# A change to a kernel

A Trainium2 kernel in raw Bass. Each change is traced through the code before it is run; then its result is given, and at the end why.

## The inputs

From the reference program:

~~~python
D_MODEL = 2048
BATCH = 1
SEQ = 256
DEPTH = 2
CHUNK = 64
N_MIXERS = 2
Q_BLOCK = 128
MLA_HEADS = 16
QK_NOPE = 128
QK_ROPE = 64
V_HEAD = 128
Q_LORA = 512
KV_LORA = 512
ROPE_THETA = 10000.0
MLA_QK = QK_NOPE + QK_ROPE
MLA_WIDTH = MLA_HEADS * V_HEAD
MLA_IN = Q_LORA + KV_LORA + QK_ROPE + MLA_WIDTH
ML_HEADS = 8
ML_QK = 128
ML_V = 256
ML_QK_WIDTH = ML_HEADS * ML_QK
ML_WIDTH = ML_HEADS * ML_V
CONV_W = 4
ML_IN = 2 * ML_QK_WIDTH + 2 * ML_WIDTH + 2 * ML_HEADS + ML_WIDTH
ALPHA = (2 * DEPTH) ** 0.25
BETA = (8 * DEPTH) ** -0.25
EPS = 1e-6
DEPTH_2 = 1
HEAD_DIM = 128
N_HEADS_A = D_MODEL // 256
N_KV_A = max(1, N_HEADS_A // 4)
N_HEADS_B = D_MODEL // 256
GRID_W = 64
NA_ROWS = 8
NA_COLS = 16
ROPE_AXIS_DIM = HEAD_DIM // 2
D_FF = -(-(8 * D_MODEL) // (3 * 256)) * 256
NORM_EPS = 1e-6
D_IN = sum(IN_SPLITS)
_drawn_inputs = setup_inputs
def setup_inputs(seed=0):
    out = dict(first_inputs(seed))
    for name, value in second_inputs(seed + 1).items():
        if name != "x":
            out[name + "_2"] = value
    return out
def setup_inputs(seed=0):
    import zlib
    import numpy as np
    out = dict(_drawn_inputs(seed))
    spreads = {}
    factors = {'mla_q_norm': 8.0,
     'mla_kv_norm': 8.0,
     'ml_conv_b': 8.0,
     'ml_head_norm': 8.0,
     'b_ada_2': 3.21,
     'norm1_w_2': 8.0,
     'q_norm_w_2': 8.0,
     'k_norm_w_2': 8.0,
     'nat_rpb_2': 8.0,
     'norm2_w_2': 3.644}
    for name, (base, spread) in spreads.items():
        noise = np.random.default_rng([zlib.crc32(name.encode()), seed]).standard_normal(out[name].shape)
        drawn = base * np.exp(spread * noise) if base else spread * noise
        out[name] = __import__('jax').numpy.asarray(drawn.astype(out[name].dtype))
    for name, factor in factors.items():
        out[name] = (out[name] * factor).astype(out[name].dtype)
    return out
~~~

## The kernel

This version passes the check below. Parts that the changes do not touch are left out, as marked.

~~~python
from contextlib import ExitStack
import concourse.bass as bass
from concourse import mybir
import numpy as np
ALU = mybir.AluOpType
ACT = mybir.ActivationFunctionType
AX_X = mybir.AxisListType.X
F32 = mybir.dt.float32
F32R = mybir.dt.float32r
I32 = mybir.dt.int32
P = 128
SEQ = 256
TOK = SEQ // P
D = 2048
KD = D // P
COLS = 1024
HALF = 512
# ... lines 18 to 20 left out
MLA_H, NOPE, ROPE, LORA = 16, 128, 64, 512
MLA_SCALE = float(NOPE + ROPE) ** -0.5
ALPHA = 4.0 ** 0.25
ML_H, ML_QK, ML_V = 8, 128, 256
# ... lines 25 to 30 left out
D_FF = 5632
KF = D_FF // P
FFN_PASSES = D_FF // HALF
PACK = {}
for _name, _n in (("q_norm", 4), ("kv_norm", 4), ("ln_w0", 16), ("ln_b0", 16), ("head_norm", 16), ("conv_w", 64),
                  ("conv_b", 16), ("norm1", 16), ("norm2", 16), ("c", 16)):
    PACK[_name] = (sum(n for _, n in PACK.values()), _n)
# ... lines 38 to 44 stand in the diff
B_Z = B_C + 16
B_QR = B_Z + 16
# ... lines 47 to 61 left out
B_FFN = B_WO + 32
B_DOWN = B_FFN + 16 * FFN_PASSES
# ... lines 64 to 88 left out
LAST_BLOCK = {"c": B_Z, "z1": B_QR, "qr": B_QN, "qn0": B_QN + 4, "qn1": B_KN, "kn0": B_KN + 4, "kn1": B_V,
              "v0": B_V + 4, "v1": B_Z0, "z0": B_MO, "mo0": B_MO + 16, "mo1": B_CONV, "mlq": B_CONV + 16,
              "mlk": B_VOZ, "lo0": B_LO + 16, "lo1": B_QA, "qa": B_KVA, "kva": B_QB, "qb": B_KB, "kb": B_VB,
              "vb": B_MERGE, "wo0": B_WO + 16, "wo1": B_FFN, "down0": B_DOWN + KF, "down1": B_DOWN + 2 * KF}
for _n, _name in enumerate(("mv0", "mv1", "mo_0", "mo_1", "mz0", "mz1")):
# ... lines 94 to 97 left out
for _p in range(FFN_PASSES):
    LAST_BLOCK[f"ffn{_p}"] = B_FFN + 16 * (_p + 1)
BANKS_BEFORE = {_name: 4 * _n for _n, _name in enumerate(
    ("cT", "x1Ta", "x1Tb", "yTa", "yTb", "hTa", "hTb", "mTa", "mTb", "h2Ta", "h2Tb"))}
TURN_COUNT = {}
# ... lines 103 to 110 stand in the diff
    ADA_BESIDE[f"ffn{_p}"] = 8
CASTS = {}
# ... lines 113 to 136 left out
def two_block_kernel(nc, positions, x, xT, pack, const, gate_b, qk_norm, rpbT, mla_w_in, mla_w_qb, mla_w_kvb,
# ... lines 138 to 141 left out
    with ExitStack() as ctx:
        def at(name, kb, shape, dt=F32):
            return nc.alloc_sbuf_tensor_at(name, shape, dt, offset=BASE + int(kb * K))
# ... lines 145 to 153 left out
        acc_g = at("acc_g", 104, [P, D])
# ... lines 155 to 164 left out
        z_tok = at("z_tok", 152, [P, TOK, D])
# ... lines 166 to 179 left out
        qkT = at("qkT", 144, [P, ML_H, 2, SEQ])
        h_tok = at("h_tok", 144, [P, ML_H, TOK, ML_V])
        mv = at("mv", 160, [P, TOK, ML_H, ML_V + 1])
        conv_tmp = at("conv_tmp", 177, [P, 8, SEQ])
# ... lines 184 to 194 stand in the diff
        ybH = at("ybH", 152, [P, N_A, SEQ], F32R)
        kbT = at("kbT", 160, [P, N_A, SEQ])
# ... lines 197 to 205 left out
        merged = sig_a
        FH = at("FH", 112, [P, KF, SEQ], F32R)
# ... lines 208 to 218 stand in the diff
        A_col = at("A_col", 206.1875, [P, 16])
        st = at("st", 206.25, [P, TOK, 4, 6])
# ... lines 221 to 239 left out
        sin_t = at("sin_t", 108.5, [P, TOK, 32])
        pos_i = at("pos_i", 108.75, [P, TOK], I32)
# ... lines 242 to 248 stand in the diff
        gF = at("gF", 132, [8, SEQ])
        gM = at("gM", 133, [8, SEQ])
        causal = at("causal", 134, [P, SEQ])
        G_col = at("G_col", 135, [P, TOK, ML_H])
        E_col = at("E_col", 135.0625, [P, TOK, ML_H])
# ... lines 254 to 262 left out
        ps = ctx.enter_context(nc.psum_tensor("ps", [P, 8 * HALF], F32))
# ... lines 264 to 274 left out
        ada_used = sem("ada_used")
# ... lines 276 to 279 left out
        def ev(name):
            if name not in events:
                events[name] = sem("e_" + name)
            return events[name]
# ... lines 284 to 318 left out
        def landed(n, j):
            two = max(0, min(n + 1, B_DOWN) - B_FFN)
            two = (two + RING - 1 - j) // RING if two > 0 else 0
            return 16 * (n // RING + 1 + two)
        def acc_part(u):
            vec, part = u // 4, (u % 4) * HALF
# ... lines 325 to 327 left out
        flat = "p a b -> p (a b)"
# ... lines 329 to 340 left out
        def _(sp):
            def rows(w, k):
                return w[bass.ds(k * P, P), :] if not isinstance(k, int) else w[k * P:(k + 1) * P, :]
            def stream(n0, nb, source):
                first = 0
                if n0 == 0:
                    for j in range(RING):
                        dst, src = source(j, j)
                        if j == 0:
                            sp.dma_start(dst[:, HALF:COLS], src[:, HALF:COLS]).then_inc(w_landed[j], 16)
                        else:
                            sp.dma_start(dst, src).then_inc(w_landed[j], 16)
# ... lines 353 to 355 left out
                    for j in range(RING, nb):
                        if j % RING == 0:
                            load_x(j // RING + 1)
                        dst, src = source(j, j % RING)
                        sp.wait_ge(lo_ready, j - RING + 1)
                        sp.dma_start(dst, src).then_inc(w_landed[j % RING], 16)
                    return
                with sp.Fori(first, nb // RING) as g:
                    for j in range(RING):
                        dst, src = source(RING * g + j, j)
                        sp.wait_ge(lo_ready, n0 + RING * g + j - RING + 1)
                        sp.dma_start(dst, src).then_inc(w_landed[j], 16)
# ... lines 368 to 393 left out
            def load(name, dst, src):
                sp.dma_start(dst, src).then_inc(ev(name), 16)
# ... lines 396 to 420 left out
            def cst(name):
                o, n = CONST[name]
                return const[:, o:o + n]
# ... lines 424 to 471 left out
            for c in range(2):
                for q in range(c, 2):
                    cols_ = slice(q * COLS + c * HALF, q * COLS + (c + 1) * HALF)
                    sp.wait_ge(ev(f"result{q}"), 2 + c - q)
                    sp.dma_start(out[0, P:2 * P, cols_], X[:, 1, cols_]).then_inc(ev("stored"), 16)
            sp.wait_ge(ev("stored"), 96)
        @block.gpsimd
        def _(pool):
            def load(name, dst, src):
                pool.dma_start(dst, src).then_inc(ev(name), 16)
            def cst(name, p0=0, p1=P):
                o, n = CONST[name]
                return const[p0:p1, o:o + n]
            def bcast(dst, row):
                return dst, row.partition_broadcast(P)
            def ada_units(u0, u1):
                def four(u, g, wait):
                    for j in range(RING):
                        if wait:
                            pool.wait_ge(ada_used, 16 * u + (RING * g + (j - RING + 1)))
# ... lines 492 to 508 left out
            load("pack", pk[:, :], pack)
            load("ident", ident[:, :], cst("ident"))
            load("pos", pos_i[:, :], positions)
            load("inv_freq", inv_freq[:, :], cst("inv_freq"))
            init_acc(acc_s[:, :, :].rearrange(flat), 0, 2 * D, 8)
            for half in range(2):
                load("gate_bias", gate_bias[32 * half:32 * half + 8, :], gate_b[8 * half:8 * half + 8, :])
            pool.wait_ge(block_done, 8)
            load("small1", small_raw[:, :, :],
# ... lines 518 to 522 left out
            for half in range(2):
                load("small2", small_raw[:, :, 32 * half:32 * half + 8],
                     ml_w_in[0][:, 6144 + 8 * half:6152 + 8 * half].rearrange("(k p) n -> p k n", p=P))
            init_acc(acc_g[:, :], 2 * D, D, 12)
# ... lines 527 to 532 stand in the diff
                     rpbT[:, :, 5 - half:5 - half + REL_R])
                for end, r0 in enumerate((0, PAD_ROWS + REL_C)):
                    load("padded", padded[half, r0:r0 + PAD_ROWS, :].rearrange("j c -> (j c)")
                         .rearrange("(p n) -> p n", p=32), cst("zeros", 64 * half + 32 * end, 64 * half + 32 * end + 32))
# ... lines 537 to 540 left out
            init_acc(acc_s[:, :, :].rearrange(flat), 3 * D, 2 * D, 20)
            pool.wait_ge(ev("padded"), 96)
            for qc in range(GRID_W):
                src = bass.AP(padded.tensor, padded.offset + (GRID_W - 1 - qc) * row,
                              [[(2 * GRID_W - 1) * row, 2], [1, GRID_W * row]])
                load("bias", na_bias[qc::GRID_W, :, :, :].rearrange("p c h i -> p (c h i)"), src)
            ada_units(12, 20)
            pool.wait_ge(*complete("mTa"))
            init_acc(acc_g[:, :], 5 * D, D, 24)
            ada_units(20, N_UNITS)
            pool.wait_ge(*complete("ffn10"))
            load("final_row", *bcast(final_row[:, :], final_w))
        @block.scalar
        def _(act):
# ... lines 555 to 559 left out
            def hi_block(n, j, count):
                act.wait_ge(w_landed[j], count)
                if not isinstance(n, int) or n >= RING:
                    act.wait_ge(block_done, n - RING + 1)
                nc.scalar.copy(hi[:, j, :], raw[:, j, :]).then_inc(hi_ready, 1)
# ... lines 565 to 598 left out
            def whole(name, dst, scale=1.0, width=4 * HALF):
                g = turn(name)
                src = ps[:, g:g + width]
                (nc.scalar.mul(dst, src, scale) if scale != 1.0 else nc.scalar.copy(dst, src)) \
                    .then_inc(freed_sem["act"], 1)
            def operand_part(names, part, event, gain, shift, after_second=lambda: None, after_fourth=lambda: None):
                name = names[part]
                g = grp(name)
                for k in range(8):
                    kk = 8 * part + k
# ... lines 609 to 616 left out
                    ins = nc.scalar.activation(tmp[:, (kk % 4) * SEQ:(kk % 4 + 1) * SEQ],
                                               ps[:, g + k * SEQ:g + (k + 1) * SEQ], ACT.Identity,
# ... lines 619 to 624 stand in the diff
                    nc.scalar.activation(scratch(tok, q), X[:, tok, q * COLS:(q + 1) * COLS], ACT.Square,
                                         accum_out=ss[:, 2 * q + tok:2 * q + tok + 1]).then_inc(ev("x_squares"), 1)
            def rms_tile(n, squares):
                act.wait_ge(ev("x_squares"), squares)
                act.wait_ge(ev("rms"), n)
                for q in range(2):
                    c = slice(q * COLS, (q + 1) * COLS)
                    nc.scalar.mul(h_norm[:, 0, c], X[:, 0, c], ry[:, 0:1]).then_inc(ev("h_norm0"), 1)
            def x_hi(q):
                act.wait_ge(ev(f"xT{q}"), 16)
                nc.scalar.copy(XH[:, x_part(q), :], xT_raw[:, x_part(q), :]).then_inc(ev("x_hi"), 1)
# ... lines 636 to 638 left out
            nc.scalar.copy(hi[:, 0, 0:HALF], raw[:, 0, 0:HALF]).then_inc(ev("hi0_half"), 1)
            act.wait_ge(w_landed[0], 16)
            nc.scalar.copy(hi[:, 0, HALF:COLS], raw[:, 0, HALF:COLS]).then_inc(hi_ready, 1)
# ... lines 642 to 645 left out
            def inputs_before(b):
                if b % RING == 0:
                    x_hi(b // RING + 1)
                if b == 15:
                    act.wait_ge(ev("small1"), 16)
                    nc.scalar.copy(small_parts[:, :, 0, :], small_raw[:, :, :]).then_inc(ev("small_hi"), 1)
# ... lines 652 to 664 left out
            def key_rope_before(b):
                if b == 9:
                    act.wait_ge(*complete("kr"))
                    nc.scalar.copy(krf[:, :], ps[:, grp("kr"):grp("kr") + SEQ]).then_inc(freed_sem["act"], 1)
# ... lines 669 to 709 left out
            def mla_copy(h):
# ... lines 711 to 713 left out
                nc.scalar.copy(probT[:, :], ps[:, mla_turned:mla_turned + 3 * P]).then_inc(A1["copied"], 1)
            def mla_hi(h):
                act.wait_ge(A1["backed"], h + 1)
                nc.scalar.copy(YH[:, mla_head(h), :], ps[:, mla_back:mla_back + SEQ]).then_inc(A1["hi"], 1)
# ... lines 718 to 720 left out
            for k in range(24):
# ... lines 722 to 725 left out
                if k == 7:
                    act.wait_ge(*half_of("z0"))
                    nc.scalar.copy(z_tok[:, 0, 0:COLS], T("z0", 0)).then_inc(ev("z0_freed0"), 1)
                if k == 8:
                    act.wait_ge(*complete("z0"))
                    nc.scalar.copy(z_tok[:, 1, 0:COLS], T("z0", 1)).then_inc(freed_sem["act"], 1)
# ... lines 732 to 737 left out
                if k == 9:
                    act.wait_ge(ev("z0_freed0"), 1)
                    act.wait_ge(freed_sem["act"], FREED["z0"][1])
# ... lines 741 to 761 left out
            nc.scalar.copy(mods[:, 0, :], columns("ada1a", 0)).then_inc(freed_sem["act"], 1)
# ... lines 763 to 782 left out
            turn("mlq")
            rest_blocks(B_CONV + 16, 4, 16, conv_before(0))
            act.wait_ge(ev("small2"), 32)
            nc.scalar.copy(small_parts[:, :, 0, :], small_raw[:, :, :]).then_inc(ev("small_hi"), 1)
            first4(B_VOZ)
            turn("mlk")
# ... lines 789 to 794 left out
            link(nc.scalar.activation(ge[:, :], ge[:, :], ACT.Exp))
            nc.scalar.activation(ge[:, :], ge[:, :], ACT.Ln, bias=1.0).then_inc(ev("log1p"), 1)
            v_out("mv0", 0)
# ... lines 798 to 805 stand in the diff
            first4(B_VOZ + 48)
            each_tok("mo_0", lambda t: oz[:, t, 0:COLS], ACT.Sigmoid)
            rest(B_VOZ + 48, 16)
            first4(B_VOZ + 64)
            each_tok("mo_1", lambda t: oz[:, t, COLS:], ACT.Sigmoid)
# ... lines 811 to 846 left out
            nc.scalar.mul(scale0[:, :], ident[:, :], ry[:, 0:1]).then_inc(ev("scale0"), 1)
            fourth(B_QA)
            square_root(4, 1)
            def row_copy(q):
                cols_ = slice(q * COLS, (q + 1) * COLS)
                nc.scalar.copy(X[:, 0, cols_], ps[:, row0_at(q):row0_at(q) + COLS]).then_inc(ev("row_copied"), 1)
# ... lines 853 to 862 left out
            for q in range(2):
                cols_ = slice(q * COLS, (q + 1) * COLS)
                act.wait_ge(ev("x2_rows"), 1 + q)
                nc.scalar.activation(h_norm[:, 1, cols_], X[:, 1, cols_], ACT.Square,
# ... lines 867 to 878 left out
            operand_part(("hTa", "hTb"), 1, "h_full", *modulated)
            rest_blocks(B_QA, 8, 16)
# ... lines 881 to 886 stand in the diff
            first4(B_KB)
            whole("qb", qbT[:, :, :].rearrange(flat), HD_SCALE)
            rest(B_KB, 16)
            first4(B_VB)
            whole("kb", kbT[:, :, :].rearrange(flat))
            def turned_before(b):
                if b == 11:
                    whole("g1", g_row[:, :])
                if b == 13:
                    whole("qaT", qaT[:, :, :].rearrange(flat), HD_SCALE)
                if b == 15:
                    whole("kaT", kaT[:, :, :].rearrange(flat), width=2 * SEQ)
# ... lines 899 to 902 left out
            def blk_exps(p):
# ... lines 904 to 917 left out
                if p >= 2:
# ... lines 919 to 921 left out
                    nc.scalar.copy(H[:, hh, :], ps[:, value_slot:value_slot + SEQ]).then_inc(A3["hi"], 1)
            def gate_half(name, tok, dst):
                if tok == 0:
                    act.wait_ge(*half_of(name))
                    nc.scalar.copy(dst[:, 0, :], T(name, 0)).then_inc(ev(name + "_freed0"), 1)
                else:
                    act.wait_ge(*complete(name))
                    nc.scalar.copy(dst[:, 1, :], T(name, 1)).then_inc(freed_sem["act"], 1)
# ... lines 930 to 986 left out
            def ffn_hi(p):
                act.wait_ge(ev("ffn_turned"), p + 1)
                g = grp(f"ffn{p}")
                nc.scalar.copy(FH[:, 4 * p:4 * p + 4, :].rearrange(flat), ps[:, g:g + COLS]) \
# ... lines 991 to 994 left out
            for p in range(FFN_PASSES):
                n0 = B_FFN + 16 * (p + 1)
                first4(n0)
# ... lines 998 to 1003 stand in the diff
                    rest(n0, 16, g0=2)
            whole("g2", g2_row[:, :])
# ... lines 1006 to 1014 left out
            def result(tok, cols_):
                nc.scalar.mul(X[:, tok, cols_], X[:, tok, cols_], ry[:, tok:tok + 1]).then_inc(ev("result0"), 1)
# ... lines 1017 to 1033 left out
        def _(dve):
# ... lines 1035 to 1047 left out
            def ada_block(u, k):
# ... lines 1049 to 1052 left out
                else:
                    dve.wait_ge(ada_used, m)
                dve.wait_ge(ada_landed[m % RING], 16 * (m // RING + 1))
                nc.vector.scalar_tensor_tensor(out=acc, in0=ada_raw[:, m % RING, :], scalar=c_act[:, k:k + 1], in1=acc,
                                               op0=ALU.mult, op1=ALU.add).then_inc(ada_used, 1)
# ... lines 1058 to 1070 left out
            def rest_blocks(n0, b0, b1, nb, name=None, hooks=(), before=lambda b: None, beside=None):
                name, start = beside or (name, 0)
                nb -= start
                count = ADA_BESIDE.get(name, 0)
# ... lines 1075 to 1183 left out
            def split_operand(part, event, n0, first_lo=False):
                for k, n in ((0, 1), (1, 1), (2, 2), (4, 2), (6, 2)) if part == 0 else ((k, 2) for k in range(8, 16, 2)):
# ... lines 1186 to 1191 left out
                    nc.vector.tensor_tensor(l, src, h.bitcast(F32), ALU.subtract).then_inc(tile_split, 1)
                    if first_lo and k == 0:
                        lo_block(n0, 0)
            nc.vector.memset(ones[:, :], 1.0).then_inc(ev("ones"), 1)
            def x_lo(q):
                dve.wait_ge(ev("x_hi"), q + 1)
                nc.vector.tensor_tensor(XL[:, x_part(q), :], xT_raw[:, x_part(q), :],
                                        XH[:, x_part(q), :].bitcast(F32), ALU.subtract).then_inc(ev("x_lo"), 1)
            x_lo(0)
            dve.wait_ge(ev("hi0_half"), 1)
            nc.vector.tensor_tensor(lo[:, 0, 0:HALF], raw[:, 0, 0:HALF], hi[:, 0, 0:HALF].bitcast(F32),
                                    ALU.subtract).then_inc(ev("lo0_half"), 1)
            dve.wait_ge(hi_ready, 1)
            nc.vector.tensor_tensor(lo[:, 0, HALF:COLS], raw[:, 0, HALF:COLS], hi[:, 0, HALF:COLS].bitcast(F32),
                                    ALU.subtract).then_inc(lo_ready, 1)
# ... lines 1207 to 1244 left out
            def key_lo():
                dve.wait_ge(ev("small_hi"), 1)
                nc.vector.tensor_tensor(small_parts[:, :, 1, :], small_raw[:, :, :],
                                        small_parts[:, :, 0, :].bitcast(F32), ALU.subtract).then_inc(ev("small_lo"), 1)
            def fold_table():
                dve.wait_ge(ev("ident"), 16)
# ... lines 1251 to 1330 left out
            def mla_gated(h):
                after(inverse[h])
                dve.wait_ge(A1["summed"], h + 1)
                if h == 0:
                    dve.wait_ge(freed_sem["act"], FREED["z1"][1])
# ... lines 1336 to 1347 left out
            def mla_lo(h):
                dve.wait_ge(A1["hi"], h + 1)
                hd = mla_head(h)
                nc.vector.tensor_tensor(YL[:, hd, :], ps[:, mla_back:mla_back + SEQ], YH[:, hd, :].bitcast(F32),
                                        ALU.subtract).then_inc(A1["lo"], 1)
# ... lines 1353 to 1456 left out
            nc.vector.tensor_tensor(small_parts[:, :, 1, 0:40], small_raw[:, :, 0:40],
                                    small_parts[:, :, 0, 0:40].bitcast(F32), ALU.subtract).then_inc(ev("small_lo"), 1)
            first4(B_VOZ)
            turn("mlk")
            for tok in range(TOK):
                mark(nc.vector.memset(mv[:, tok, :, ML_V:ML_V + 1], 1.0))
            rest_blocks(B_VOZ, 4, 16, 16, "mv0", before=conv_before(1))
# ... lines 1464 to 1470 left out
            link(nc.vector.tensor_scalar(ge[:, :], gf[:, :], -1.0, None, ALU.mult))
            nc.vector.tensor_tensor(ge[:, :], ge[:, :], gf[:, :], ALU.min).then_inc(ev("neg_abs"), 1)
# ... lines 1473 to 1475 left out
            link(nc.vector.scalar_tensor_tensor(out=gf[:, :], in0=gf[:, :], scalar=0.0, in1=ge[:, :], op0=ALU.min,
                                                op1=ALU.subtract))
            link(nc.vector.tensor_tensor_scan(gF[:, :], gM[:, :], gf[:, :], 0.0, ALU.mult, ALU.add))
            link(nc.vector.tensor_tensor(gi[:, :], gi[:, :], gF[:, :], ALU.subtract))
# ... lines 1480 to 1493 stand in the diff
            first4(B_VOZ + 64)
            def gate_z(name, q):
# ... lines 1496 to 1502 left out
            def decay_argument(h):
                b = 4 * HALF
                if h == 0:
                    dve.wait_ge(M2["prep"], 1)
                    mark(nc.vector.tensor_copy(G_col[:, :, :].rearrange(flat), ps[:, 6 * HALF:6 * HALF + 16]))
                    nc.vector.tensor_copy(E_col[:, :, :].rearrange(flat), ps[:, 6 * HALF + 16:6 * HALF + 32]) \
# ... lines 1509 to 1569 left out
            def split_y(name, k0, ks):
                for k in ks:
# ... lines 1572 to 1576 left out
                    nc.vector.scalar_tensor_tensor(out=XL[:, k0 + k, :], in0=ps[:, o:o + SEQ],
                                                   scalar=col("head_norm", k0 + k),
                                                   in1=XH[:, k0 + k, :].bitcast(F32), op0=ALU.mult, op1=ALU.subtract) \
# ... lines 1580 to 1585 left out
            rest_blocks(B_LO, 4, 6, 16, "lo0")
            gate_z("mz1", 1)
            norm_factors(8)
            rest_blocks(B_LO, 6, 7, 16, "lo0")
            gated(8, 8)
            rest_blocks(B_LO, 7, 9, 16, "lo0")
            split_y("yTb", 8, range(4))
            rest_blocks(B_LO, 9, 10, 16, "lo0")
            split_y("yTb", 8, range(4, 8))
# ... lines 1595 to 1600 stand in the diff
                    mark(nc.vector.tensor_copy(mods[:, 0, :], columns(name, 0)))
                o = PACK[norm][0]
                free(nc.vector.scalar_tensor_tensor(out=A_col[:, :], in0=columns(name, int(shift)), scalar=1.0,
                                                    in1=pk[:, o:o + 16], op0=ALU.add, op1=ALU.mult))
            rest_blocks(B_LO + 16, 7, 16, 16, "lo1")
            def rms_token(tok, n_squares, src, by_sqrt=False):
                dve.wait_ge(ev("x_squares"), n_squares)
                if src is None:
                    src = ss[:, 4 + tok:5 + tok]
                    link(nc.vector.tensor_tensor(src, ss[:, tok:tok + 1], ss[:, 2 + tok:3 + tok], ALU.add))
                if by_sqrt:
                    root_start(1.0 / D, src, tok)
                else:
                    rsqrt(1, 1.0 / D, src, ev("rms"), at=tok)
            def normalise_second(halves):
                for half in halves:
                    cols_ = slice(half * COLS, (half + 1) * COLS)
                    nc.vector.tensor_scalar(h_norm[:, 1, cols_], X[:, 1, cols_], ry[:, 1:2], None, ALU.mult) \
# ... lines 1619 to 1627 left out
            def x2_rows(tok):
                for q in range(2):
                    cols_ = slice(q * COLS, (q + 1) * COLS)
                    dve.wait_ge(ev(f"x2_weighted{tok}"), q + 1)
                    nc.vector.scalar_tensor_tensor(out=X[:, tok, cols_], in0=X[:, tok, cols_],
                                                   scalar=ry[:, tok:tok + 1], in1=row_b[:, cols_], op0=ALU.mult,
                                                   op1=ALU.add).then_inc(ev("x2_rows"), 1)
            last_residual("lo1", 0)
            dve.wait_ge(ev("rows1"), 64)
            x2_weighted(0, 3, "row_root")
            last_residual("lo1", 1)
# ... lines 1639 to 1650 left out
            rest_blocks(B_QA, 4, 8, 16)
            split_operand(1, "h_full", B_QA)
# ... lines 1653 to 1658 stand in the diff
                def squares():
                    link(nc.vector.tensor_tensor(sq, x, x, ALU.mult))
                    link(nc.vector.tensor_reduce(ss[:, 0:heads], sq, AX_X, ALU.add))
                def scale():
                    rsqrt(heads, 1.0 / HD, ss[:, 0:heads])
                    link(nc.vector.tensor_tensor(x, x, ry[:, 0:heads].unsqueeze(2).broadcast_to([P, heads, HD]),
                                                 ALU.mult))
                def gain():
                    link(nc.vector.tensor_tensor(x, x, qkn[:, which, :].unsqueeze(1).broadcast_to([P, heads, HD]),
# ... lines 1668 to 1670 left out
            def rope_heads(x, heads, tok, event):
                v = x.rearrange("p h (i two) -> p h i two", two=2)
# ... lines 1673 to 1677 left out
                c, s = (tab[:, tok, :].unsqueeze(1).broadcast_to([P, heads, HD // 2]) for tab in (cos2, sin2))
# ... lines 1679 to 1735 left out
            def blk_lo(h):
                H, L, hh = blk_head(h)
                dve.wait_ge(A3["hi"], h + 1)
                nc.vector.tensor_tensor(L[:, hh, :], ps[:, value_slot:value_slot + SEQ],
                                        H[:, hh, :].bitcast(F32), ALU.subtract).then_inc(A3["lo"], 1)
# ... lines 1741 to 1825 left out
            dve.wait_ge(freed_sem["act"], FREED["g1"][1])
# ... lines 1827 to 1845 left out
            def ffn_lo(p):
                g = grp(f"ffn{p}")
                dve.wait_ge(ev("ffn_hi"), p + 1)
                nc.vector.tensor_tensor(FL[:, 4 * p:4 * p + 4, :].rearrange(flat), ps[:, g:g + COLS],
                                        FH[:, 4 * p:4 * p + 4, :].rearrange(flat).bitcast(F32),
                                        ALU.subtract).then_inc(product_done, 1)
# ... lines 1852 to 1854 left out
            for p in range(FFN_PASSES):
                n0 = B_FFN + 16 * (p + 1)
                nb = 16 if p < FFN_PASSES - 1 else KF
                first4(n0)
# ... lines 1859 to 1864 stand in the diff
                    rest(n0, nb, g0=2)
            first4(B_DOWN + KF)
            dve.wait_ge(freed_sem["act"], FREED["g2"][1])
# ... lines 1868 to 1880 left out
            def last_quarter(c):
                dve.wait_ge(*(complete("down1") if c else three_of("down1")))
                cols_ = slice(COLS + c * HALF, COLS + (c + 1) * HALF)
# ... lines 1884 to 1886 left out
                nc.vector.tensor_tensor(X[:, 1, cols_], X[:, 1, cols_], t, ALU.add).then_inc(ev("x4"), 1)
# ... lines 1888 to 1896 left out
            for c in range(2):
                cols_ = slice(COLS + c * HALF, COLS + (c + 1) * HALF)
# ... lines 1899 to 1902 left out
        def _(pe):
            mm = nc.tensor.matmul
# ... lines 1905 to 1988 left out
            def small_linear(name, n, count):
                g = start(name)
                pe.wait_ge(ev("small_lo"), count)
# ... lines 1992 to 2025 left out
            def first_block(g, b):
                for c in range(2):
                    for w, xs in ((hi, (XH, XL)), (lo, (XH,))):
                        if b == 0 and c == 0:
                            pe.wait_ge(ev("hi0_half" if w is hi else "lo0_half"), 1)
                        else:
                            pe.wait_ge(hi_ready if w is hi else lo_ready, b + 1)
                        for x in xs:
                            pe.wait_ge(ev("x_hi" if x is XH else "x_lo"), 1)
# ... lines 2035 to 2040 left out
            pe.wait_ge(ev("ones"), 1)
# ... lines 2042 to 2073 left out
            def mla_scores(h):
# ... lines 2075 to 2080 left out
                for blk, (o, nk) in enumerate(MLA_UNITS):
                    t = slice(blk * P, (blk + 1) * P)
                    dst = ps[:, mla_score + o:mla_score + o + nk]
                    mm(dst, qT[:, hd, t], kT[:, hd, 0:nk], start=(blk == 0), stop=False, skip_group_check=True)
                    ins = mm(dst, qrT[:, hd // 2, t], krT[:, hd % 2, 0:nk], start=False, stop=True,
                             skip_group_check=True)
# ... lines 2087 to 2132 left out
            def out_part(b, tok):
# ... lines 2134 to 2138 left out
                if b == 0 and tok == 1:
                    pe.wait_ge(freed_sem["act"], FREED["z0"][1])
# ... lines 2141 to 2167 left out
            def ada_columns(name, vecs, units):
                g = start(name)
                pe.wait_ge(ada_used, 16 * units)
# ... lines 2171 to 2181 left out
            unread(grp("mlq"), 1)
            turn_first("x1Ta", X, x1_ready, first_token)
            turn_first("x1Ta", X, x1_ready, second_token)
            unread(grp("mlq"), 2)
            x1_tiles = chunks_ready("x1Ta")
            feature_major("mlq", B_CONV, 16, XH, XL, x1_tiles, blocks=(0, 5), hi_first=True)
# ... lines 2188 to 2190 left out
            feature_major("mlq", B_CONV, 16, XH, XL, x1_tiles, blocks=(5, 16))
            feature_major("mlk", B_CONV + 16, 16, XH, XL)
            token_major("mv0", B_VOZ, 16, XH, XL, then=lambda b: small_linear("gates", 40, 2) if b == 13 else None)
            for n, name in enumerate(("mv1", "mo_0", "mo_1")):
                token_major(name, B_VOZ + 16 * (n + 1), 16, XH, XL)
            def prepare_heads():
                pe.wait_ge(freed_sem["act"], FREED["mo_1"][1])
                pe.wait_ge(ev("exp_m"), 1)
                for n, src in enumerate((gi, gF)):
                    for tok in range(TOK):
# ... lines 2201 to 2213 stand in the diff
                b = 5 * HALF
                kk, qq = qkT[:, h, 1, :], qkT[:, h, 0, :]
                mm(ps[:, b:b + SEQ], kk[:, 0:P], qq, start=True, stop=True, skip_group_check=True)
                mm(ps[:, b + SEQ:b + SEQ + P], kk[:, P:SEQ], qq[:, P:SEQ], start=True, stop=True,
                   skip_group_check=True).then_inc(M2["st"], 1)
            def head_values(h):
                pe.wait_ge(M2["w"], h + 1)
                d = decay[:, h % 2, :]
                for tok in range(TOK):
# ... lines 2223 to 2228 left out
                    for n, (w, s) in enumerate(parts):
                        ins = mm(ps[:, b:b + ML_V + 1], w, mv[:, s, h, :], start=(n == 0),
# ... lines 2231 to 2237 stand in the diff
                    head_values(b // 4)
                    if b // 4 + 1 < ML_H:
                        head_scores(b // 4 + 1)
            token_major("mz0", B_VOZ + 64, 16, XH, XL, then=heads_after)
            token_major("mz1", B_VOZ + 80, 16, XH, XL, then=lambda b: heads_after(16 + b),
                        first_free=(ev("mz0_first"), 1))
            pe.wait_ge(M2["w"], ML_H)
# ... lines 2245 to 2247 left out
            token_major("lo0", B_LO, 16, XH, XL, y_tiles, blocks=(0, 1), first_free=(ev("mz1_first"), 1))
            transposes("yTa", operand_tiles(oz, 0)[8:], {0: (M2["h"], 15), 4: (M2["h"], 16)})
            token_major("lo0", B_LO, 16, XH, XL, y_tiles, blocks=(1, 7))
            pe.wait_ge(M2["y"], 16)
# ... lines 2252 to 2263 stand in the diff
            for n in range(4):
                if n == 0:
                    pe.wait_ge(ev("x2_weighted0"), 1)
                if n == 2:
                    pe.wait_ge(freed_sem["dve"], FREED["lo1"][1])
                o = row0_at(n // 2) + n % 2 * HALF
                mm(ps[:, o:o + HALF], ident[:, :], row_b[:, n * HALF:(n + 1) * HALF], start=True, stop=False,
                   skip_group_check=True)
            for n in range(4):
# ... lines 2273 to 2276 left out
                ins = mm(ps[:, o:o + HALF], scale0[:, :], X[:, 0, n * HALF:(n + 1) * HALF], start=False, stop=True,
                         skip_group_check=True)
# ... lines 2279 to 2292 left out
            token_major("kva", B_KVA, 8, XH, XL, per_block=2)
            feature_major("qb", B_QB, 16, XH, XL)
# ... lines 2295 to 2301 stand in the diff
                                       for tok in range(TOK)])
                if b == 11:
# ... lines 2304 to 2307 left out
            def blk_head_step(p):
                if p == 0:
                    pe.wait_ge(freed_sem["act"], FREED["vb"][1])
                if p < 2 * N_A:
                    if p:
                        pe.wait_ge(A3["exped"], 2 * p)
                    for i in (2 * p, 2 * p + 1):
                        h, t = p % N_A, slice(i % 2 * P, (i % 2 + 1) * P)
                        q, k = (qbT[:, h, t], kbT[:, h, :]) if p < N_A else (qaT[:, h, t], kaT[:, h // (N_A // N_KV), :])
                        o = score_slot(i)
                        mm(ps[:, o:o + SEQ], q, k, start=True, stop=True, skip_group_check=True) \
                            .then_inc(A3["scored"], 1)
                if 2 <= p:
# ... lines 2321 to 2325 left out
                    for t in range(TOK):
                        v = vb_tok[:, t, h * HD:(h + 1) * HD] if h < N_A \
                            else kva_tok[:, t, N_KV + (h - N_A) // (N_A // N_KV), :]
                        ins = mm(ps[:, o:o + SEQ], v, probT2[:, t, :], start=(t == 0), stop=(t == TOK - 1),
                                 skip_group_check=True)
# ... lines 2331 to 2388 left out
            def turn_product(p):
                pe.wait_ge(ev("ffn_product"), p + 1)
                g = grp(f"ffn{p}")
                for f in range(4):
                    for tok in range(TOK):
                        o = g + f * SEQ + tok * P
                        ins = nc.tensor.transpose(ps[:, o:o + P], tmp[:, tok * HALF + f * P:tok * HALF + (f + 1) * P],
                                                  ident[:, :])
# ... lines 2397 to 2405 left out
            for p in range(1, FFN_PASSES):
                token_major(f"ffn{p}", B_FFN + 16 * p, 16, XH, XL, then=product_before(p))
            def down0_after(b):
# ... lines 2409 to 2415 stand in the diff
    c = np.zeros((P, N_CONST), np.float32)
    def put(name, value, rows=P):
        o, n = CONST[name]
        c[:rows, o:o + n] = np.asarray(value, np.float32).reshape(rows, n)
    put("ident", np.eye(P))
    put("inv_freq", np.tile(10000.0 ** (-np.arange(0, ROPE, 2) / ROPE), (P, 1)))
    p, t = np.arange(P)[:, None], np.arange(SEQ)[None]
    put("causal", np.where(p <= t, 0.0, NEG))
    qc, kc = (np.arange(P) % GRID_W)[:, None], np.arange(GRID_W)[None]
    start = np.clip(qc - NA_COLS // 2, 0, GRID_W - NA_COLS)
    put("window", np.where((kc >= start) & (kc < start + NA_COLS), 0.0, NEG))
    inv = (np.float32(10000.0) ** (-np.arange(0, HD // 2, 2, dtype=np.float32) / (HD // 2))).astype(np.float32)
    tok = np.arange(SEQ)
    ang = np.concatenate([(tok // GRID_W).astype(np.float32)[:, None] * inv,
# ... lines 2430 to 2435 stand in the diff
    import concourse.bacc as _bacc
    from concourse.bass_utils import run_bass_kernel_spmd as _run
    i = {n: np.asarray(a) for n, a in inputs.items()}
# ... lines 2439 to 2444 left out
    args = {
        "positions": i["positions"].reshape(TOK, P).T, "x": i["x"], "xT": i["x"][0].T,
        "pack": np.concatenate([pack[n] for n in PACK], axis=1), "const": shape_constants(),
        "gate_b": i["ml_gate_b"].reshape(2 * ML_H, 1),
        "qk_norm": np.concatenate([i["q_norm_w_2"], i["k_norm_w_2"]], axis=0),
# ... lines 2450 to 2468 left out
~~~

## The check

Each version is built for the chip and then run in the instruction-level simulator with its race detector on. The run must end, and the outputs must be finite and agree with the reference within bounds. A version can fail by a data race, a semaphore race, a deadlock, NaN or inf, wrong values, a read of memory that it has not written, or a refusal by the build. The simulator fills memory that was never written with NaN and refuses most reads of bytes that still belong to an earlier tile.

## Change 1, to the kernel above

~~~diff
--- before.py
+++ after.py
@@ -38,7 +38,7 @@
 N_PACK = sum(n for _, n in PACK.values())
 CONST = {}
 for _name, _n in (("ident", 128), ("inv_freq", 32), ("causal", 256), ("window", 64), ("zeros", PAD_ROWS * N_A * REL_R // 32),
-                  ("cos", 128), ("sin", 128)):
+                  ("cos", 128), ("sin", 128), ("select", 1024)):
     CONST[_name] = (sum(n for _, n in CONST.values()), _n)
 N_CONST = sum(n for _, n in CONST.values())
 B_C = 0
@@ -103,8 +103,8 @@
 for _name in GROUP:
     if _name not in LAST_BLOCK and _name not in BANKS_BEFORE:
         TURN_COUNT[_name] = len(TURN_COUNT) + 1
-ADA_BESIDE = {"z1": 16, "kv": 12, "z0": 16, "mo0": 16, "mo1": 14, "mlq": 0, "mlk": 4, "mv0": 16, "mv1": 20, "mo_0": 20,
-              "mo_1": 20, "mz0": 6, "mz1": 6, "lo0": 8, "lo1": 10,
+ADA_BESIDE = {"z1": 20, "kv": 12, "z0": 16, "mo0": 16, "mo1": 14, "mlq": 0, "mlk": 4, "mv0": 16, "mv1": 17, "mo_0": 17,
+              "mo_1": 18, "mz0": 8, "mz1": 8, "lo0": 8, "lo1": 10,
               "qa": 8, "kb": 12, "vb": 16, "ga0": 12, "ga1": 12, "gb0": 12, "gb1": 16, "oa0": 6, "ob0": 6, "oa1": 6,
               "ob1": 6, "wo0": 12, "wo1": 12}
 for _p in range(1, 9):
@@ -184,11 +184,13 @@
         oz = at("oz", 176.5, [P, TOK, D])
         z_tmp = at("z_tmp", 136, [P, TOK, COLS])
         decay = at("decay", 192.5, [P, 2, 384])
-        select = at("select", 195.5, [P, ML_H, P], F32R)
+        select = at("select", 195.5, [8, ML_H, P])
         h_norm = at("h_norm", 160, [P, TOK, D])
         qa_tok = at("qa_tok", 128, [P, TOK, N_A, HD])
         yaL = at("yaL", 128, [P, N_A, SEQ], F32R)
         g_row = at("g_row", 136, [P, D])
+        gate1_hi = at("gate1_hi", 136, [P, D], F32R)
+        gate_lo = at("gate_lo", 104, [P, D], F32R)
         qaT = at("qaT", 144, [P, N_A, SEQ])
         yaH = at("yaH", 144, [P, N_A, SEQ], F32R)
         qbT = at("qbT", 152, [P, N_A, SEQ])
@@ -208,11 +210,13 @@
         FL = at("FL", 156, [P, KF, SEQ], F32R)
         xsq = at("xsq", 64, [P, 2 * TOK, COLS])
         g2_row = at("g2_row", 96, [P, D])
+        gate2_hi = at("gate2_hi", 96, [P, D], F32R)
         final_row = at("final_row", 56, [P, D])
         last_x = at("last_x", 48, [P, COLS])
         tmp = at("tmp", 200, [P, COLS])
         ident = at("ident", 204, [P, P])
         ones = at("ones", 204.5, [P, P])
+        ones_r = at("ones_r", 204.5, [P, P], F32R)
         pk = at("pk", 205, [P, N_PACK])
         c_act = at("c_act", 206, [P, 16])
         mods = at("mods", 206.0625, [P, 2, 16])
@@ -242,7 +246,6 @@
         pos_f = at("pos_f", 108.78125, [P, TOK])
         inv_freq = at("inv_freq", 108.8125, [P, 32])
         gate_bias = at("gate_bias", 207.375, [64, 1])
-        ge_parts = at("ge_parts", 128, [P, SEQ], F32R)
         gi = at("gi", 129, [8, SEQ])
         gf = at("gf", 130, [8, SEQ])
         ge = at("ge", 131, [8, SEQ])
@@ -527,6 +530,7 @@
             ada_units(5, 6)
             pool.wait_ge(*complete("gates"))
             load("causal", causal[:, :], cst("causal"))
+            load("select", select[:, :, :].rearrange(flat), cst("select", 0, 8))
             row = N_A * REL_R
             for half in range(2):
                 load("padded", padded[half, PAD_ROWS:PAD_ROWS + REL_C, :].rearrange("j (h i) -> j h i", h=N_A),
@@ -619,6 +623,11 @@
                                                scale=gain(kk), bias=shift(kk))
                     if kk % 2 or kk == 0:
                         ins.then_inc(ev(event), 1)
+            def gate_hi(dst, units):
+                act.wait_ge(ada_used, 16 * units)
+                for q in range(2):
+                    cols_ = slice(q * COLS, (q + 1) * COLS)
+                    nc.scalar.copy(dst[:, cols_], acc_g[:, cols_]).then_inc(ev("gate_hi"), 1)
             def half_squares(q, event, scratch, toks=range(TOK)):
                 for tok in toks:
                     act.wait_ge(ev(event), 2 * q + tok + 1)
@@ -798,8 +807,6 @@
             rest(B_VOZ + 16, 16)
             act.wait_ge(ev("stabiliser"), 1)
             nc.scalar.activation(gF[:, :], gF[:, :], ACT.Exp, scale=-1.0).then_inc(ev("exp_m"), 1)
-            act.wait_ge(ev("ge_zero"), 1)
-            nc.scalar.copy(ge_parts[0:8, :], ge[:, :]).then_inc(ev("ge_hi"), 1)
             first4(B_VOZ + 32)
             v_out("mv1", 1)
             rest(B_VOZ + 32, 16)
@@ -881,6 +888,7 @@
             first4(B_KVA)
             each_tok("qa", lambda t: qa_tok[:, t].rearrange(flat))
             rest(B_KVA, 8)
+            gate_hi(gate1_hi, 12)
             first4(B_QB)
             each_tok("kva", lambda t: kva_tok[:, t].rearrange(flat), width=HALF)
             rest(B_QB, 16)
@@ -998,6 +1006,8 @@
                 ffn_silu(p)
                 rest_blocks(n0, 4, 8)
                 ffn_hi(p)
+                if p == FFN_PASSES - 2:
+                    gate_hi(gate2_hi, 24)
                 if p < FFN_PASSES - 1:
                     rest_blocks(n0, 8, 16)
                 else:
@@ -1480,14 +1490,8 @@
             link(nc.vector.tensor_tensor_scan(gM[:, :], gi[:, :], gi[:, :], 0.0, ALU.max, ALU.max))
             mark(nc.vector.tensor_scalar(ge[:, :], gM[:, :], -1.0, None, ALU.mult))
             nc.vector.tensor_tensor(gF[:, :], gF[:, :], gM[:, :], ALU.add).then_inc(ev("stabiliser"), 1)
-            nc.vector.memset(ge_parts[:, :].bitcast(F32), 0.0).then_inc(ev("ge_zero"), 1)
             rest(B_VOZ + 16, 16, "mv1")
             first4(B_VOZ + 32)
-            dve.wait_ge(ev("ge_hi"), 1)
-            nc.vector.tensor_tensor(ge_parts[32:40, :], ge[:, :], ge_parts[0:8, :].bitcast(F32), ALU.subtract) \
-              .then_inc(ev("heads_ready"), 1)
-            one, two = (ident[:, o:o + ML_H].unsqueeze(2).broadcast_to([P, ML_H, P]) for o in (0, 32))
-            nc.vector.tensor_tensor(select[:, :, :], one, two, ALU.add).then_inc(ev("heads_ready"), 1)
             rest(B_VOZ + 32, 16, "mo_0")
             first4(B_VOZ + 48)
             rest(B_VOZ + 48, 16, "mo_1")
@@ -1595,6 +1599,12 @@
             rest_blocks(B_LO, 10, 16, 16, "lo0")
             first4(B_LO + 16)
             residual("lo0", 0, [lambda b=b: rest_blocks(B_LO + 16, b, b + 1, 16, "lo1") for b in (4, 5, 6)])
+            def gate_split(src, n):
+                for q in range(2):
+                    cols_ = slice(q * COLS, (q + 1) * COLS)
+                    dve.wait_ge(ev("gate_hi"), 2 * n - 1 + q)
+                    nc.vector.tensor_tensor(gate_lo[:, cols_], acc_g[:, cols_], src[:, cols_].bitcast(F32),
+                                            ALU.subtract).then_inc(ev("gate_lo"), 1)
             def modulation(name, norm, shift):
                 turn(name)
                 if shift:
@@ -1653,6 +1663,7 @@
             rest_blocks(B_QA, 8, 16, 16, beside=("qa", 4))
             first4(B_KVA)
             rest(B_KVA, 8, "kva")
+            gate_split(gate1_hi, 1)
             first4(B_QB)
             def norm_heads(x, heads, which):
                 sq = tmp[:, 0:heads * HD].rearrange("p (h e) -> p h e", e=HD)
@@ -1859,6 +1870,8 @@
                 ffn_product(p)
                 rest_blocks(n0, 4, 8, nb, f"ffn{p + 1}")
                 ffn_lo(p)
+                if p == FFN_PASSES - 2:
+                    gate_split(gate2_hi, 2)
                 if p < 8:
                     rest_blocks(n0, 8, 16, 16, f"ffn{p + 1}")
                 else:
@@ -2201,13 +2214,13 @@
                         o = 6 * HALF + 16 * n + 8 * tok
                         ins = nc.tensor.transpose(ps[:, o:o + 8], src[:, tok * P:(tok + 1) * P], ident[0:8, 0:8])
                 ins.then_inc(M2["prep"], 1)
-                pe.wait_ge(ev("heads_ready"), 2)
+                pe.wait_ge(ev("select"), 16)
                 pe.wait_ge(ev("qk"), 16)
             def head_scores(h):
                 if h >= 1:
                     pe.wait_ge(M2["arg"], h)
                 b = 4 * HALF
-                mm(ps[:, b:b + SEQ], select[:, h, :], ge_parts[:, :], start=True, stop=True,
+                mm(ps[:, b:b + SEQ], select[:, h, :], ge[:, :], start=True, stop=True,
                    skip_group_check=True).then_inc(M2["bc"], 1)
                 if h >= 1:
                     pe.wait_ge(M2["w"], h)
@@ -2231,7 +2244,7 @@
                                  stop=(n == len(parts) - 1), skip_group_check=True)
                     ins.then_inc(M2["pv"], 1)
             def heads_after(b):
-                if b == 1:
+                if b == 0:
                     prepare_heads()
                     head_scores(0)
                 if b % 4 == 3:
@@ -2252,12 +2265,14 @@
             transposes("yTb", operand_tiles(oz, 8))
             token_major("lo0", B_LO, 16, XH, XL, y_tiles, blocks=(7, 16))
             token_major("lo1", B_LO + 16, 16, XH, XL, half_done=True)
-            def ada_row(name, units):
+            def ada_row(name, src, count):
                 g = start(name)
-                pe.wait_ge(ada_used, 16 * units)
+                pe.wait_ge(ev("gate_lo"), count)
                 for n in range(4):
-                    ins = mm(ps[:, g + n * HALF:g + (n + 1) * HALF], ones[:, :], acc_g[:, n * HALF:(n + 1) * HALF],
-                             start=True, stop=True, skip_group_check=True)
+                    for part in (src, gate_lo):
+                        ins = mm(ps[:, g + n * HALF:g + (n + 1) * HALF], ones_r[:, :],
+                                 part[:, n * HALF:(n + 1) * HALF], start=part is src, stop=part is gate_lo,
+                                 skip_group_check=True)
                 done(ins)
             h_ready = [(ev("h_norm0"), 1), (ev("h_norm1"), 1)]
             pe.wait_ge(ev("rows1"), 64)
@@ -2295,7 +2310,7 @@
             feature_major("kb", B_KB, 16, XH, XL)
             def vb_after(b):
                 if b == 6:
-                    ada_row("g1", 12)
+                    ada_row("g1", gate1_hi, 2)
                 if b == 9:
                     pe.wait_ge(ev("qk_roped"), 2)
                     transposes("qaT", [(h * SEQ + tok * P, qa_tok[:, tok, h, :]) for h in range(N_A)
@@ -2409,7 +2424,7 @@
                 if b == 5:
                     turn_product(FFN_PASSES - 1)
                 if b == 12:
-                    ada_row("g2", 24)
+                    ada_row("g2", gate2_hi, 4)
             token_major("down0", B_DOWN, KF, FH, FL, lambda k: (product_done, k // 4 + 1), then=down0_after)
             token_major("down1", B_DOWN + KF, KF, FH, FL, half_done="quarters")
 def shape_constants():
@@ -2430,6 +2445,7 @@
                           (tok % GRID_W).astype(np.float32)[:, None] * inv], axis=1).astype(np.float64)
     for name, f in (("cos", np.cos), ("sin", np.sin)):
         put(name, f(ang).reshape(TOK, P, HD // 2).transpose(1, 0, 2))
+    put("select", np.repeat(np.eye(8), P, axis=1), 8)
     return c
 _OUTS = [((1, SEQ, D), "float32")]
 def kernel(**inputs):
~~~

### Trace

1. The diff, hunk by hunk.
- `CONST` gains `"select"`, 1024 columns.
- `ADA_BESIDE` counts change for z1, mv1, mo_0, mo_1, mz0, mz1.
- `select` becomes F32 `[8, 8, 128]` at 195.5 KiB; new `gate1_hi` (136 KiB) and `gate_lo` (104 KiB), F32R, 8 KiB each.
- New `gate2_hi` (96 KiB, F32R) and `ones_r` (204.5 KiB, F32R).
- `ge_parts` is removed.
- Pool loads `select`, event `select` += 16.
- ACT: `gate_hi` copies `acc_g` into a hi tensor, event `gate_hi`.
- ACT: the `ge_parts` copy and the wait on `ge_zero` go.
- ACT: `gate_hi(gate1_hi, 12)` after the kva blocks, `gate_hi(gate2_hi, 24)` at p = 9.
- DVE: `ge_zero`, the `ge_hi` wait and both `heads_ready` writes go.
- DVE: `gate_split` writes `gate_lo`, called after kva and at p = 9.
- PE: waits on `select` for 16; matmul `select[:, h, :]` by `ge`; heads prepared at b = 0.
- PE: `ada_row` uses `ones_r`, two matmuls per bank, waits on `gate_lo` 2 and 4.
- Host fills `select`.

2. `ADA_BESIDE` sum. Old changed entries: 16 + 20 + 20 + 20 + 6 + 6 = 88. New: 20 + 17 + 17 + 18 + 8 + 8 = 88. The running total is 4 ahead after z1, 1 ahead after mv1, 2 behind after mo_0, 4 behind after mo_1, 2 behind after mz0 and level after mz1. The running total at later passes is therefore unchanged. The lines tying the Pool loads to those passes are left out.

3. The `select` path. The host value `np.repeat(np.eye(8), P, axis=1)` is 8 × 1024, row r holding ones in columns 128r to 128r+127. The DMA source `cst("select", 0, 8)` is `[8, 1024]` F32 and the destination flattened is `[8, 1024]` F32. The matmul has lhsT `[8, 128]` and rhs `ge` `[8, 256]`, so out[m, t] = ge[h, t], 256 columns of bank 4. Both operands start at partition 0 and are F32. PE waits `pe.wait_ge(ev("select"), 16)` and one DMA supplies 16. The tensor spans 195.5 to 199.5 KiB, above `decay` (192.5 + 3 = 195.5) and below `tmp` at 200. Is an earlier user of those bytes finished? The load follows `pool.wait_ge(*complete("gates"))`; earlier tenants there are in omitted lines.

4. Removed waits. Before, PE's read of the `ge` data was ordered through `heads_ready`. Now DVE writes `ge` in `mark(nc.vector.tensor_scalar(ge[:, :], gM[:, :], -1.0, ...))`, and the next DVE instruction increments `stabiliser`. ACT waits on `stabiliser`, increments `exp_m`, and `prepare_heads` waits `ev("exp_m")` for 1. The Trainium skill, page "PSUM — Partial Sum Buffer", states that the VectorE queue is strict FIFO and that an increment attached to an engine instruction fires at its completion. The removed ACT copy of `ge` stood behind `act.wait_ge(ev("stabiliser"), 1)`, so the same edge now reaches PE through `exp_m`. No consumer of `ge_zero`, `ge_hi` or `heads_ready` remains in the printed lines.

5. `prepare_heads` at b = 0. It waits for `FREED["mo_1"]`, which ACT gives in `each_tok("mo_1", ...)` after `first4(B_VOZ + 64)`. Those four blocks need `block_done` only for n − RING + 1; the value of RING is left out, and with four blocks issued first they depend on blocks of mo_1. PE has finished mo_1 by then, so no cycle shows.

6. `gate_hi` and `gate_lo` counts. ACT: first call raises `gate_hi` to 1, 2; second to 3, 4. DVE `2 * n - 1 + q`: n = 1 waits 1, 2; n = 2 waits 3, 4. `gate_lo` reaches 2 after the first split and 4 after the second, matching `ada_row("g1", gate1_hi, 2)` and `ada_row("g2", gate2_hi, 4)`. `FFN_PASSES` = 5632 / 512 = 11, so p = 9 is hit once on each engine. Can `ada_used` reach 192 and 384 in time? The code that counts DVE's ada blocks per pass is left out, so this stays open.

7. `gate_lo` against `acc_g`. `acc_g = at("acc_g", 104, [P, D])` and `gate_lo = at("gate_lo", 104, [P, D], F32R)` are the same 8 KiB. `gate_split` reads `acc_g[:, cols_]` and writes `gate_lo[:, cols_]`, an in-place elementwise subtract. For q = 0 DVE waits `gate_hi` ≥ 1, so ACT's read of that half is complete; q = 1 touches the other half after count 2. For the second round Pool rewrites `acc_g` after `pool.wait_ge(*complete("mTa"))`, a PE event later than the g1 matmuls. Here `gate_lo` is written under its own name before PE reads it, by way of `ev("gate_lo")`.

8. `gate1_hi` against `g_row`, both 136 to 144 KiB. ACT writes `gate1_hi`, PE reads it in `ada_row("g1")`, and ACT writes `g_row` in `whole("g1", g_row[:, :])` after `turn("g1")`, which appears to follow PE's `done`; its body is omitted. `qa_tok` is 128 to 136 KiB and `qaT` starts at 144, so neither overlaps. `gate2_hi` and `g2_row` at 96 KiB follow the same pattern. Does FFN data live at 96 to 104 KiB at p = 9? `FH` starts at 112 and `xsq` ends at 64 + 16 = 80; other tenants are omitted.

9. PSUM groups in `ada_row`. For n = 0: bank g, first matmul `start=True` on `src`, second `start=False` on `gate_lo`, 512 columns. n = 1 to 3 use the next banks. One group per bank, opened by its first matmul, so the sum hi + lo is formed correctly.

10. `ones_r`. It is declared `at("ones_r", 204.5, [P, P], F32R)` over the bytes of `ones`. Who writes it? The diff contains `ones_r` twice: the declaration and the operand `ones_r[:, :]` in `ada_row`. The only printed writer of those bytes is `nc.vector.memset(ones[:, :], 1.0).then_inc(ev("ones"), 1)`, under the name `ones`, and it is unchanged. The name is new, so no omitted line of the passing version can write it. Ordering is not the trouble: PE passed `pe.wait_ge(ev("ones"), 1)` long before. The first matmul of `ada_row("g1")`, at b = 6 of vb, reads a tensor never written as itself, whose bytes still belong to `ones`. The simulator refuses most reads of bytes that still belong to an earlier tile. This differs from `gate_lo`, `gate1_hi` and `gate2_hi`, each of which has a write under its own name.

11. A build refusal over the same operand? The printed F32R operands are produced by instructions whose output is F32R (`nc.scalar.copy(XH...)`, the subtracts), and the old memset on `ge_parts` went through `.bitcast(F32)`. `ones_r` has no F32R producer at all. Whether the build checks the producer of an F32R matmul operand, the Trainium skill does not say, so this remains a possibility without a line to rest on.

12. Weighing. The read of `ones_r` happens on every schedule and has no write under that name, so it ranks first. A build refusal on the unproduced F32R operand would come earlier but is unsupported by printed lines. Races or a deadlock from the moved `ada_used` waits and the early writes at 96, 136 and 195.5 KiB are possible only through omitted code. The forecast is a refused read at the first g1 matmul.

Verdict before the run: it reads memory that it has not written, or goes out of bounds (chance of passing: 17 in 100).

### Result

The version read memory that it had not written, or went out of bounds.

~~~text
RuntimeError: Attempt to read data for sbuf tensor ones_r_122 (id: 79) accessed memory that's potentially conflicting with
  - ones_121 (line 144, 
~~~

## Trying a fix

Step 10 found it: the refused read is of `ones_r` (`ones_r_122`, id 79), and the conflicting tile is `ones_121`; the message is cut after line 144. A repair must write `ones_r` as F32R while keeping the F32 readers of `ones` valid.

~~~diff
--- before.py
+++ after.py
@@ -216,6 +216,7 @@
         tmp = at("tmp", 200, [P, COLS])
         ident = at("ident", 204, [P, P])
-        ones = at("ones", 204.5, [P, P])
+        ones_raw = at("ones_raw", 204.5, [P, P])
         ones_r = at("ones_r", 204.5, [P, P], F32R)
+        ones = ones_r[:, :].bitcast(F32)
         pk = at("pk", 205, [P, N_PACK])
         c_act = at("c_act", 206, [P, 16])
@@ -1203,5 +1204,7 @@
                     if first_lo and k == 0:
                         lo_block(n0, 0)
-            nc.vector.memset(ones[:, :], 1.0).then_inc(ev("ones"), 1)
+            nc.vector.memset(ones_raw[:, :], 1.0).then_inc(ev("ones_raw"), 1)
+            dve.wait_ge(ev("ones_raw"), 1)
+            nc.vector.tensor_copy(ones_r[:, :], ones_raw[:, :]).then_inc(ev("ones"), 1)
             def x_lo(q):
                 dve.wait_ge(ev("x_hi"), q + 1)
~~~

The copy gives `ones_r` its own F32R write, in place as in `gate_split`, and `ones` becomes a view of that tile, so neither name conflicts. The wait on `ones_raw` orders the copy after the memset, and PE's wait for 1 on `ones` now covers the copy. No space is added. The risks are a left-out use of `ones` that a bitcast view does not serve, one more semaphore, and a hidden fault at the early gate tiles. Passing is likelier than not. Chance of passing: 77 in 100.

The patched version passed the check.

The run confirms that an F32R write under `ones_r`, with `ones` as a view of that tensor, satisfies the check; a chip was not tried. The patch only quiets the check: the copy puts the same 1.0 back in the same bytes, at the price of one more DVE instruction, wait and semaphore. The try's "must write `ones_r`" is too strong: the operand in `ada_row` could instead be read through an F32R view of the tensor that owned the bytes.

## Why change 1 failed

The deciding rule comes from the check and its message, not from a skill page: the simulator refuses most reads of bytes that still belong to another tensor, this one included. Before the change, `ada_row` read `ones[:, :]` under the name that wrote it. By the code, only the checker objects: a chip would read the same ordered bytes of 1.0 under either name (not run).

The trace in hindsight. Step 10 decided it and holds on recount. Steps 2, 3, 5, 6 and 8 rested partly on left-out lines. The failing run got past the build, which settles step 11: no refusal over the F32R operand without an F32R producer. The patched version alters only the declarations and the writes of the tile of ones, so it keeps the new `ada_used` waits, the `select` load and the tensors at 96, 104 and 136 KiB; the race and deadlock doubts of step 12 did not appear in its simulator run.

To carry over. When a change declares a second tensor over bytes of an existing one, for another dtype or for any other reason, look for a write under the new name before its first read. Without one this simulator refuses most such reads, while one written tensor, with a `.bitcast` view of it for the other dtype, passed here.
